# A change to a kernel

A Trainium2 kernel in Tile for eight cores. Each change is traced through the code before it is run; then its result is given, and at the end why.

## The inputs

From the reference program:

~~~python
D_MODEL = 1024
BATCH = 1
SEQ = 256
DEPTH = 1
A_HEADS = 8
A_HEAD_DIM = 64
A_WIDTH = A_HEADS * A_HEAD_DIM
MOBA_BLOCK = 256
MOBA_TOPK = 3
MOBA_QCHUNK = 128
M_HEADS = 4
M_HEAD_DIM = 128
M_WIDTH = M_HEADS * M_HEAD_DIM
M_CONV = 4
M_CHUNK = 64
N_EXPERTS = 32
TOP_K = 4
D_FF = 1024
SWIGLU_LIMIT = 7.0
SWIGLU_ALPHA = 1.702
MOE_BLOCK = 256
ROPE_THETA = 10000.0
EPS = 1e-6
NEG = -1e30
IN_SIZES = (A_WIDTH, A_WIDTH, A_WIDTH, M_WIDTH, M_WIDTH, M_WIDTH, M_WIDTH, M_HEADS, M_HEADS, D_MODEL, D_MODEL)
IN_SPLITS = tuple(sum(IN_SIZES[:i + 1]) for i in range(len(IN_SIZES) - 1))
IN_COLS = sum(IN_SIZES)
kernel_name = 'hybrid_moba_mlstm_moe_block'
_drawn_inputs = setup_float32
def setup_float32(seed: int = 0) -> dict:
    key = jax.random.key(0)
    ks = jax.random.split(key, 18)
    f32 = jnp.float32
    L = DEPTH
    def nrm(k, shape, scale):
        return jax.random.normal(k, shape, f32) * scale
    return {
        'x': nrm(ks[0], (BATCH, SEQ, D_MODEL), 1.0),
        'norm_mix_w': 1.0 + nrm(ks[1], (L, D_MODEL), 0.02),
        'w_in': nrm(ks[2], (L, D_MODEL, IN_COLS), D_MODEL ** -0.5),
        'm_conv_w': nrm(ks[3], (L, M_CONV, 2 * M_WIDTH), M_CONV ** -0.5),
        'm_conv_b': nrm(ks[4], (L, 2 * M_WIDTH), 0.01),
        'm_gate_bias': jnp.concatenate([nrm(ks[5], (L, M_HEADS), 0.1),
                                        3.0 + 3.0 * jax.random.uniform(ks[6], (L, M_HEADS), f32)], axis=-1),
        'm_head_norm_w': 1.0 + nrm(ks[7], (L, M_WIDTH), 0.02),
        'w_branch': nrm(ks[8], (L, A_WIDTH + M_WIDTH, D_MODEL), A_WIDTH ** -0.5),
        'w_out': nrm(ks[9], (L, D_MODEL, D_MODEL), D_MODEL ** -0.5),
        'norm_ffn_w': 1.0 + nrm(ks[10], (L, D_MODEL), 0.02),
        'w_router': nrm(ks[11], (L, D_MODEL, N_EXPERTS), D_MODEL ** -0.5),
        'b_router': nrm(ks[12], (L, N_EXPERTS), 0.01),
        'w_mlp1': nrm(ks[13], (L, N_EXPERTS, D_MODEL, 2 * D_FF), D_MODEL ** -0.5),
        'b_mlp1': nrm(ks[14], (L, N_EXPERTS, 2 * D_FF), 0.01),
        'w_mlp2': nrm(ks[15], (L, N_EXPERTS, D_FF, D_MODEL), D_FF ** -0.5),
        'b_mlp2': nrm(ks[16], (L, N_EXPERTS, D_MODEL), 0.01),
        'norm_final_w': 1.0 + nrm(ks[17], (D_MODEL,), 0.02),
    }
def setup_float32(seed=0):
    import zlib
    import numpy as np
    out = dict(_drawn_inputs(seed))
    spreads = {}
    factors = {'m_conv_b': 3.531,
     'm_head_norm_w': 2.82,
     'b_mlp1': 8.0,
     'b_mlp2': 8.0,
     'norm_final_w': 2.869}
    for name, (base, spread) in spreads.items():
        noise = np.random.default_rng([zlib.crc32(name.encode()), seed]).standard_normal(out[name].shape)
        drawn = base * np.exp(spread * noise) if base else spread * noise
        out[name] = __import__('jax').numpy.asarray(drawn.astype(out[name].dtype))
    for name, factor in factors.items():
        out[name] = (out[name] * factor).astype(out[name].dtype)
    return out
def setup_inputs():
    return {k: jnp.asarray(v).astype(jnp.bfloat16) for k, v in setup_float32(0).items()}
~~~

## The kernel

This version passes the check below. Parts that the changes do not touch are left out, as marked.

~~~python
import math
import numpy as np
import concourse.bass as bass
from concourse import mybir
from concourse.replica_groups import PhysicalAddress, get_dma_mask_from_physical, logical_to_physical_core_id
AXES = ("core_a", "core_b", "hbm")
GROUPS = [list(range(8))]
F32, BF, F16 = mybir.dt.float32, mybir.dt.bfloat16, mybir.dt.float16
I32, U32 = mybir.dt.int32, mybir.dt.uint32
ALU = mybir.AluOpType
ACT = mybir.ActivationFunctionType
AX = mybir.AxisListType
EPS = 1e-6
CAP = 64
DEPTH = 4
def input_shard_spec():
    return {
        "w_branch": (None, None, AXES),
        "w_out": (None, None, AXES),
        "w_router": (None, AXES, None),
        "w_mlp1": (None, AXES, None, None),
        "b_mlp1": (None, AXES, None),
        "w_mlp2": (None, AXES, None, None),
        "b_mlp2": (None, AXES, None),
    }
def _tables():
    inv = 10000.0 ** (-np.arange(0, 64, 2, dtype=np.float32) / 64)
    ang = np.arange(256, dtype=np.float32)[:, None] * inv[None, :]
    cs = np.zeros((128, 256), np.float16)
    cos, sin = np.cos(ang).T, np.sin(ang).T
    cs[0:32] = cs[32:64] = cos
    cs[64:96] = -sin
    cs[96:128] = sin
    return cs
def kernel(tc, ins, outs):
    nc = tc.nc
    V, S, G, T = nc.vector, nc.scalar, nc.gpsimd, nc.tensor
    x_d = ins["x"]
    w_in = ins["w_in"]
    w1_d, w2_d = ins["w_mlp1"], ins["w_mlp2"]
    cs_np = _tables()
    cs_d = nc.inline_tensor(cs_np, name="ropetab")
    S.preload_act_table_set("natural_log_exp_and_others")
    NB = 15
    wp = tc.alloc_tile_pool(name="wts", bufs=NB)
    cp = tc.alloc_tile_pool(name="cst", bufs=1)
    pp = tc.alloc_tile_pool(name="ps", bufs=8, space=bass.MemoryType.PSUM)
    mp = tc.alloc_tile_pool(name="mix", bufs=1)
    mx_pool = tc.alloc_tile_pool(name="mixa", bufs=1)
    def bank(name, dt=F32, parts=128):
        n = 512 if dt == F32 else 1024
        return pp.tile([128, n], dt, name=name, tag="b")
    nmr = mp.tile([128, 128], BF, name="nmr")
    V.memset(nmr[:], 0.0)
    S.dma_start(out=nmr[0:8, :], in_=ins["norm_mix_w"][0, :].rearrange("(k p) -> k p", p=128))
    x_sb = mx_pool.tile([128, 2, 1024], BF, name="x_sb")
    nc.sync.dma_start(out=x_sb[:, 0, :], in_=x_d[0, 0:128, :])
    S.dma_start(out=x_sb[:, 1, :], in_=x_d[0, 128:256, :])
    cs = mp.tile([128, 256], F16, name="cs")
    S.dma_start(out=cs[:], in_=cs_d[:, :])
    pid = nc.partition_id()
    half = pid % 2
    hm = pid // 2
    chunk_dmas = []
    SYNC = mybir.DependencyInfo(mybir.DependencyClass.Sync, mybir.DependencyReason.DATA)
    def bounded_by(d, n):
        if len(chunk_dmas) >= n:
            tc.add_manual_dep(d.ins, chunk_dmas[-n].ins.name, SYNC, reason="bounded load queue")
        chunk_dmas.append(d)
    gown = mp.tile([128, 8], BF, name="gown")
    nc.sync.dma_start(out=gown[:], in_=w_in[0, bass.ds(pid * 128, 128), 3584:3592])
    wreg = mp.tile([128, 8, 512], BF, name="wreg")
    for i in range(4):
        chunk_dmas.append(nc.sync.dma_start(
            out=wreg[:, 2 * i:2 * i + 2, :],
            in_=w_in[0, 256 * i:256 * i + 256, bass.ds(pid * 512, 512)].rearrange("(k p) c -> p k c", p=128)))
    wg = mp.tile([128, 8, 256], BF, name="wg")
    rowc = mp.tile([128, 128], BF, name="rowc")
    rows = cp.tile([128, 128], BF, name="rows")
    wu = cp.tile([128, 256], BF, name="wu")
# ... lines 81 to 84 left out
    epsc = cp.tile([128, 1], F32, name="epsc")
    V.memset(epsc[:], EPS)
    lc = cp.tile([128, 2], F32, name="lc")
    V.memset(lc[:, 0:1], 7.0)
    V.memset(lc[:, 1:2], 14.0)
    mhalf = cp.tile([128, 2], F32, name="mhalf")
    V.memset(mhalf[:], -0.5)
    one32 = cp.tile([128, 1], F32, name="one32")
    V.memset(one32[:], 1.0)
    def warm(n, w=2):
        b = bank("wm")
        for _ in range(n):
            T.matmul(b[:, 0:256 * w], lhsT=wu[:, 0:128], rhs=wu[:].unsqueeze(1).to_broadcast([128, w, 256]), start=True, stop=True)
    warm(12, 1)
    cw = ins["m_conv_w"]
    vi = mp.tile([128, 128], F32, name="vi")
    G.iota(vi[:], [[1, 128]], base=0, channel_multiplier=-1, allow_small_or_imprecise_dtypes=True)
    cb = mp.tile([1, 256], BF, name="cb")
    gb8 = mp.tile([128, 8], BF, name="gb8")
    for j in range(2):
        G.dma_start(out=rowc[4 * j:4 * j + 4, :], in_=cw[0, :, bass.ds(hm * 128 + 512 * j, 128)])
        G.dma_start(out=cb[:, 128 * j:128 * j + 128], in_=ins["m_conv_b"][0:1, bass.ds(hm * 128 + 512 * j, 128)])
    G.dma_start(out=gb8[:], in_=ins["m_gate_bias"][0, :].partition_broadcast(128))
    for i in range(2):
        bounded_by(nc.sync.dma_start(
            out=wg[:, 4 * i:4 * i + 4, :],
            in_=w_in[0, 512 * i:512 * i + 512, bass.ds(3592 + half * 1024 + hm * 256, 256)].rearrange("(k p) c -> p k c", p=128)), DEPTH)
    wb = mp.tile([128, 8, 128], BF, name="wb")
    for j in range(2):
        bounded_by(nc.sync.dma_start(out=wb[:, 4 * j:4 * j + 4, :], in_=ins["w_branch"][0, 512 * j:512 * j + 512, :].rearrange("(p r) c -> p r c", r=4)), DEPTH)
    wo = mp.tile([128, 8, 128], BF, name="wo")
    bounded_by(nc.sync.dma_start(out=wo[:], in_=ins["w_out"][0, :, :].rearrange("(p r) c -> p r c", r=8)), DEPTH + 2)
    quad = cp.tile([128, 128], F32, name="quad")
    iota64 = cp.tile([128, CAP], F16, name="iota64")
    G.iota(iota64[:], [[1, CAP]], base=0, channel_multiplier=0, allow_small_or_imprecise_dtypes=True)
    iota = iota64[:]
    xo = cp.tile([128, 2, 128], BF, name="xo")
    selt = cp.tile([128, 128], F16, name="selt")
    wf4 = cp.tile([128, 256], BF, name="wf4")
    wr = cp.tile([128, 32], BF, name="wr")
    brr = cp.tile([1, 32], BF, name="brr")
    ew = cp.tile([1, 8], F32, name="ew")
    ew_d = nc.inline_tensor(np.array([[1, 2, 4, 8, 16, 16, 16, 16]], np.float32), name="ewtab")
    own = cp.tile([128, 4], F32, name="own")
    own_d = nc.inline_tensor(np.arange(32, dtype=np.float32).reshape(8, 4), name="owntab")
    b2 = cp.tile([4, 1024], BF, name="b2")
    NL = len(chunk_dmas)
    def load_c(e, i, pool, bounded=True):
        t = pool.tile([128, 4096], BF, name="wt", tag="wt") if bounded else pool
# ... lines 134 to 158 left out
                bounded_by(d, DEPTH + 1 if n < 1 else DEPTH - 1 if n == 3 else DEPTH if n < 4 * NB - 4 else 2 * DEPTH if n < 4 * NB + 4 else 4 * DEPTH)
        return t
    order = [(e, i) for e in range(4) for i in range(6)]
    wch = {}
    for e, i in order[:NB]:
        wch[e, i] = load_c(e, i, wp)
    MS = tc.manual_schedule(engines={mybir.EngineType.PE, mybir.EngineType.Activation, mybir.EngineType.DVE, mybir.EngineType.SP})
    MS.__enter__()
    mean = mp.tile([128, 128], BF, name="mean")
    V.memset(mean[:], 1.0 / 128)
    ones32 = mp.tile([128, 128], F32, name="ones32")
    V.memset(ones32[:], 1.0)
    idf = cp.tile([128, 128], F16, name="idf")
    suf = cp.tile([128, 128], F16, name="suf")
    slf = mp.tile([128, 128], F16, name="slf")
    idb = cp.tile([128, 128], BF, name="idb")
    id16, su, sl = idf[:], suf[:], slf[:]
    V.tensor_scalar(idb[:], vi[:], 0.0, None, ALU.is_equal)
    V.tensor_scalar(id16, vi[:], 0.0, None, ALU.is_equal)
    V.tensor_scalar(su, vi[:], 0.5, None, ALU.is_ge)
    V.tensor_scalar(sl, vi[:], -0.5, None, ALU.is_lt)
    neg = mp.tile([128, 128], BF, name="neg")
    V.tensor_scalar(neg[:], su, -1e30, None, ALU.mult)
    def rsq(out, in_):
        ln = cp.tile(list(out.shape), F32, name="rsq_ln", tag=f"rsq{out.shape[1]}")
        S.activation(ln[:], in_, ACT.Ln, bias=epsc[0:out.shape[0], :])
        S.activation(out, ln[:], ACT.Exp, scale=-0.5)
    def rsq_pow(out, in_):
        G.tensor_tensor(out, in_, mhalf[:, 0:in_.shape[1]], ALU.pow)
    ss = mp.tile([128, 2], F32, name="ss")
    rr = mp.tile([128, 2], F32, name="rr")
    junk = mx_pool.tile([128, 1024], BF, name="junk")
    xnT = mp.tile([128, 8, 256], BF, name="xnT")
    coln = mp.tile([128, 8], F32, name="coln")
    colc = mp.tile([128, 8], F32, name="colc")
    diag = mp.tile([128, 8, 128], BF, name="diag")
    gbc = mp.tile([128, 2], F32, name="gbc")
    gw = mp.tile([128, 8, 2], BF, name="gw")
    diag32 = mp.tile([128, 2, 128], F32, name="diag32")
    rbc = mp.tile([128, 256], F32, name="rbc")
    SEL = mp.tile([128, 256], F16, name="SEL")
    for t in range(2):
        S.activation(junk[:], x_sb[:, t, :], ACT.Square, scale=1.0 / 32, accum_out=ss[:, t:t + 1])
    rsq(rr[:], ss[:])
    tps = {}
    gT = mp.tile([8, 128], BF, name="gT")
    gall = mp.tile([8, 8, 128], BF, name="gall")
    def flip_x(t, q):
        tp = bank("tp", BF)
        for k in range(4):
            T.transpose(tp[:, k * 128:(k + 1) * 128], x_sb[:, t, (4 * q + k) * 128:(4 * q + k + 1) * 128], idb[:])
        tps[t, q] = tp[:, 0:512].rearrange("p (k c) -> p k c", k=4)
    def evac_x(t, q):
        V.tensor_tensor(xnT[:, 4 * q:4 * q + 4, t * 128:(t + 1) * 128], tps[t, q],
                        coln[:, 4 * q:4 * q + 4].unsqueeze(2).to_broadcast([128, 4, 128]), ALU.mult)
    ncp = bank("ncp", BF)
    T.transpose(ncp[:, 0:128], nmr[:], idb[:])
    V.tensor_copy(coln[:], ncp[:, 0:8])
    for t in range(2):
        for q in range(2):
            flip_x(t, q)
    gtp = bank("gtp", BF)
    T.transpose(gtp[0:8, 0:128], gown[:], idb[:])
    S.copy(gT[:], gtp[0:8, 0:128])
    snd = mp.tile([128, 8, 256], F16, name="snd")
    rcv = mp.tile([128, 8, 256], F16, name="rcv")
    first = tc.collective(replica_groups=GROUPS, shared_outs=[gall[:], rcv[:]], sems=2)
    c = first.__enter__()
    inc = c.remote_dma_broadcast_einops(gall[:], gT[:], remote_sem=c.sems[0], repeat="R p f -> S p R f")
    c.wait_inc(c.sems[0], inc, acquire=[gall[:]])
    for q in range(2):
        for t in range(2):
            evac_x(t, q)
    for t in range(2):
        V.tensor_scalar(diag32[:, t, :], vi[:], 0.0, rr[:, t:t + 1], ALU.is_equal, ALU.mult)
    V.tensor_copy(xo[:], x_sb[:, :, bass.ds(pid * 128, 128)])
    mx_pool.release()
    lp = tc.alloc_tile_pool(name="mixb", bufs=1, reuse_waits="tile")
    def proj(out, lhs):
        for k in range(8):
            T.matmul(out, lhsT=lhs(k), rhs=xnT[:, k, :], start=k == 0, stop=k == 7)
    for at, lo, n in ((0, 0, 64), (64, 32, 32), (96, 0, 32), (192, 0, 64)):
        V.tensor_copy(SEL[:, at:at + n], idf[:, bass.ds(half * 64 + lo, n)])
    V.tensor_copy(SEL[:, 128:192], idf[:, bass.ds(64 - half * 64, 64)])
    fold = mp.tile([128, 128], F16, name="fold")
    V.tensor_copy(fold[:], id16)
    for q in range(2):
        o = fold[:, 64 - 64 * q:128 - 64 * q]
        V.tensor_tensor(o, o, id16[:, 64 * q:64 * q + 64], ALU.add)
    for j in range(2):
        V.tensor_copy(gbc[:, j:j + 1], gb8[:, bass.ds(hm + 4 * j, 1)])
    rp = bank("rp")
    pb = [bank(f"pb{b}") for b in range(4)]
    for kq in range(4):
        if kq == 2:
            for t in range(2):
                T.matmul(rp[:, t * 128:t * 128 + 128], lhsT=ones32[:], rhs=diag32[:, t, :], start=True, stop=True)
            S.copy(rbc[:], rp[:, 0:256])
            cc = bank("cc", BF)
            T.transpose(cc[:, 0:128], rowc[:], idb[:])
        for b in range(4):
            for k in (2 * kq, 2 * kq + 1):
                T.matmul(pb[b][:, 0:256], lhsT=wreg[:, k, 128 * b:128 * b + 128], rhs=xnT[:, k, :], start=k == 0, stop=k == 7)
    def taps(js):
        for j in js:
            V.tensor_scalar(diag[:, j, :], idb[:], colc[:, j:j + 1], None, ALU.mult)
    V.tensor_copy(colc[:], cc[:, 0:8])
    taps(range(4))
    for b in range(4):
        V.tensor_tensor(snd[:, 2 * b, :], pb[b][:, 0:256], rbc[:], ALU.mult)
        S.copy(snd[:, 2 * b + 1, :], snd[:, 2 * b, :])
    g8p = bank("g8p", BF)
    for k in range(8):
        T.transpose(g8p[:, 8 * k:8 * k + 8], gall[:, k, :], idb[0:8, 0:8])
    g8 = g8p[:, 0:64].rearrange("p (k c) -> p k c", k=8)
    for j in range(2):
        V.tensor_copy(gw[:, :, j:j + 1], g8[:, :, bass.ds(hm + 4 * j, 1)])
    inc = c.remote_dma_broadcast_einops(rcv[:], snd[:], remote_sem=c.sems[1], rearrange="R p S f -> S p R f")
    c.wait_inc(c.sems[1], inc, acquire=[rcv[:]])
    first.__exit__(None, None, None)
    def mt(name, n=256, dt=F32, parts=128):
        return lp.tile([parts, n], dt, name=name)
    G.dma_start(out=rows[80:81, 64:128], in_=ins["m_head_norm_w"][0:1, bass.ds(pid * 64, 64)])
    G.dma_start(out=rows[8:16, :], in_=ins["norm_ffn_w"][0, :].rearrange("(k p) -> k p", p=128))
    G.dma_start(out=rows[81:82, :], in_=ins["norm_ffn_w"][0:1, bass.ds(pid * 128, 128)])
    G.dma_start(out=rows[16:80, :], in_=ins["b_mlp1"][0, :, :].rearrange("e (b p) -> (e b) p", p=128))
    wfr = mp.tile([1, 1024], BF, name="wfr")
    G.dma_start(out=wfr[:], in_=ins["norm_final_w"][:].rearrange("(a b) -> a b", a=1))
    vj = mp.tile([128, 32], I32, name="vj")
    G.iota(vj[:], [[1, 32]], base=256, channel_multiplier=-2, allow_small_or_imprecise_dtypes=True)
    G.dma_start(out=wr[:], in_=ins["w_router"][0, :, :])
    G.dma_start(out=brr[:], in_=ins["b_router"][0:1, :])
    G.dma_start(out=ew[:], in_=ew_d[:, :])
    G.dma_start(out=own[:], in_=own_d[bass.ds(pid, 1), :].partition_broadcast(128))
    G.dma_start(out=b2[:], in_=ins["b_mlp2"][0, :, :])
    fz, iz = bank("gf")[:, 0:256], bank("gi")[:, 0:256]
    for j in range(2):
        proj((fz, iz)[j], lambda k: gw[:, k, 1 - j:2 - j].to_broadcast([128, 128]))
    cps = bank("cps", BF)
    T.transpose(cps[:, 0:128], rows[:], idb[:])
    ggp = bank("ggp")
    for j in range(2):
        proj(ggp[:, 256 * j:256 * j + 256], lambda k: wg[:, k, 128 * j:128 * j + 128])
    fa, fm, ac = mt("fa"), mt("fm"), mt("ac")
    fzs, izs = fm, ac
    fe = fl = fa
    V.tensor_tensor(fzs[:], fz, rbc[:], ALU.mult)
    S.activation(fa[:], fzs[:], ACT.Abs, bias=gbc[:, 1:2])
    S.activation(fe[:], fa[:], ACT.Exp, scale=-1.0)
    S.activation(fl[:], fe[:], ACT.Ln, bias=one32[:])
    S.preload_act_table_set("exp_and_others")
    ge = mt("ge", 512)
    ggf = ge
    mga = lp.tile([128, 8, 256], F16, name="mga")
    S.copy(ggf[:], ggp[:])
    gsd = mga[:, 0:2, :]
    grv = mga[:, 2, :]
    for j in range(2):
        G.tensor_tensor(gsd[:, j, :], ggf[:, 256 * j:256 * j + 256], rbc[:], ALU.mult)
    with tc.collective(replica_groups=GROUPS, shared_outs=[grv], sems=2) as c:
        passed = c.remote_sem_update_broadcast(c.sems[1]).ins
        for arm in tc.SwitchCoreId([mybir.EngineType.Pool]):
            node = arm.node_id_4
            me, peer = [logical_to_physical_core_id(q, node, trn_type="TRN2") for q in (arm.logical, arm.logical ^ 1)]
            to = PhysicalAddress.from_phys(peer, node_id=node)
            free = get_dma_mask_from_physical(me, peer)
            mask = sum(1 << q for q in [q for q in range(16) if free >> q & 1][:8])
            c.remote_dma(grv, gsd[:, 1 - arm.logical % 2, :], remote_sem=c.sems[0], pid=to.pnc, routing_id=to.rid, dma_engine_mask=mask)
        c.wait_inc(c.sems[0], 8, acquire=[grv])
        c.wait_inc(c.sems[1], passed.remote_sem_inc(), acquire=[grv])
    taps(range(4, 8))
    V.tensor_scalar(fm[:], fzs[:], gbc[:, 1:2], 0.0, ALU.add, ALU.min)
    V.tensor_tensor(izs[:], iz, rbc[:], ALU.mult)
    bc, mc = mt("bc"), mt("mc")
    V.tensor_tensor_scan(bc[:], fm[:], fl[:], 0.0, ALU.add, ALU.subtract)
    V.scalar_tensor_tensor(ac[:], izs[:], gbc[:, 0:1], bc[:], ALU.add, ALU.subtract)
    V.tensor_tensor_scan(mc[:], ac[:], ac[:], 0.0, ALU.max, ALU.max)
    acol = mt("acol", 2)
    aj = mt("aj", 128)
    for t in range(2):
        V.scalar_tensor_tensor(aj[:], id16, 1.0, ac[:, t * 128:(t + 1) * 128], ALU.mult, ALU.mult, accum_out=acol[:, t:t + 1])
    tq, tk, kk = mt("tq", 256, F16), mt("tk", 256, F16), mt("kk", 256, F16)
    mx = mt("mx", 256)
    for t in range(2):
        V.scalar_tensor_tensor(mx[:, t * 128:(t + 1) * 128], sl, 1e30, mc[:, t * 128:(t + 1) * 128], ALU.mult, ALU.add)
    en = mt("en")
    bm = dd = en
    V.tensor_tensor(bm[:], bc[:], mc[:], ALU.add)
    wt = mt("wt_", 384)
    cols = cp.tile([128, 128], F32, name="cols")
    V.tensor_copy(cols[:], cps[:, 0:128])
    z = bank("z")
    for j in range(2):
        lo, hi = j * 256, j * 256 + 256
        T.matmul(z[:, lo:hi], lhsT=cb[0:1, j * 128:(j + 1) * 128], rhs=ones[0:1, :], start=True, stop=False)
        for sh in range(4):
            T.matmul(z[:, lo + sh:hi], lhsT=diag[:, j * 4 + 3 - sh, :], rhs=rcv[:, 3 + j, 0:256 - sh], start=False, stop=sh == 3)
    qk = bank("qk")
    for j in range(2):
        T.matmul(qk[:, 256 * j:256 * j + 256], lhsT=SEL[:, 0:128], rhs=rcv[:, j, :], start=True, stop=True)
    op_ = bank("op_")
    T.matmul(op_[64:128, 0:256], lhsT=SEL[:, 0:64], rhs=rcv[:, 6, :], start=True, stop=True, tile_position=(0, 64))
    ze = mt("ze", 512)
    zq = mt("zq", 512, F16)
    S.activation(ze[:], z[:], ACT.Tanh, scale=0.5)
    oe = mt("oe")
    ohf = oe[64:128, :]
    S.activation(ohf, op_[64:128, 0:256], ACT.Tanh, scale=0.5)
    S.activation(wt[:, 0:128], mx[:, 0:128], ACT.Exp, bias=acol[:, 0:1], scale=-1.0)
    S.activation(wt[:, 128:256], mc[:, 128:256], ACT.Exp, bias=acol[:, 0:1], scale=-1.0)
    S.activation(wt[:, 256:384], mx[:, 128:256], ACT.Exp, bias=acol[:, 1:2], scale=-1.0)
    S.activation(en[:], bm[:], ACT.Exp, scale=-1.0)
    V.tensor_tensor(tk[:], qk[:, 256:512], cs[:], ALU.mult)
    V.scalar_tensor_tensor(zq[:], ze[:], 1.0, z[:], ALU.add, ALU.mult)
    V.tensor_tensor(tq[:], qk[:, 0:256], cs[:], ALU.mult)
    vp = bank("vp")
    v_sb = lp.tile([128, 2, 192], F16, name="v_sb")
    for t in range(2):
        for r, lo, n, at in ((2, 0, 64, 0), (5, 128, 128, 64)):
            T.matmul(vp[:, t * 192 + at:t * 192 + at + n], lhsT=rcv[:, r, t * 128:(t + 1) * 128], rhs=SEL[:, lo:lo + n], start=True, stop=True)
    S.copy(v_sb[:], vp[:, 0:384].rearrange("p (t c) -> p t c", t=2))
    kkp = bank("kkp")
    T.matmul(kkp[:, 0:256], lhsT=fold[:], rhs=tk[:], start=True, stop=True)
    S.copy(kk[:], kkp[:, 0:256])
    sp = bank("sp")
    T.matmul(sp[:, 0:256], lhsT=zq[:, 256:384], rhs=zq[:, 0:256], start=True, stop=True)
    T.matmul(sp[:, 256:384], lhsT=zq[:, 384:512], rhs=zq[:, 128:256], start=True, stop=True)
    cw_t = mt("cw_t", 384, F16)
    V.scalar_tensor_tensor(cw_t[:], sp[:, 0:384], 0.25 * 128.0 ** -0.5, wt[:], ALU.mult, ALU.mult)
    sc = bank("sc")
    T.matmul(sc[:, 0:128], lhsT=idb[:], rhs=neg[:], start=True, stop=False)
    T.matmul(sc[:, 256:384], lhsT=idb[:], rhs=neg[:], start=False, stop=False)
    T.matmul(sc[:, 0:128], lhsT=tq[:, 0:128], rhs=kk[:, 0:128], start=False, stop=False)
    T.matmul(sc[:, 128:256], lhsT=tq[:, 128:256], rhs=kk[:, 0:128], start=False, stop=False)
    T.matmul(sc[:, 256:384], lhsT=tq[:, 128:256], rhs=kk[:, 128:256], start=False, stop=True)
    den, num = bank("den")[:, 0:256], bank("num")[:, 0:256]
    T.matmul(num, lhsT=v_sb[:, 0, 64:192], rhs=cw_t[:, 0:256], start=True, stop=False)
    T.matmul(num[:, 128:256], lhsT=v_sb[:, 1, 64:192], rhs=cw_t[:, 256:384], start=False, stop=True)
    T.matmul(den, lhsT=ones[:, 0:128], rhs=cw_t[:, 0:256], start=True, stop=False)
    T.matmul(den[:, 128:256], lhsT=ones[:, 0:128], rhs=cw_t[:, 256:384], start=False, stop=True)
    smx, snb, sm, srs = mt("smx", 2), mt("snb", 2), mt("sm", 2), mt("srs", 2)
    pe, pn = mt("pe", 384), mt("pn", 384, F16)
    ysnd = lp.tile([128, 256], F16, name="ysnd")
    hsq, hr, hg = mt("hsq", 256, BF), mt("hr"), mt("hg")
    pT = mt("pT", 384, F16)
    wq4 = lp.tile([128, 1], F32, name="wq4")
    V.tensor_scalar(wq4[64:128, :], cols[64:128, 80:81], 0.25, None, ALU.mult)
    V.tensor_scalar(ohf, ohf, 1.0, wq4[64:128, :], ALU.add, ALU.mult)
    S.activation(hsq[:], num, ACT.Square)
    V.tensor_reduce(smx[:, 0:1], sc[:, 0:128], AX.X, ALU.max)
    V.tensor_reduce(smx[:, 1:2], sc[:, 128:384], AX.X, ALU.max)
    V.tensor_scalar(snb[:], smx[:], -0.125, None, ALU.mult)
    V.scalar_tensor_tensor(dd[:], den, -1.0, en[:], ALU.mult, ALU.max)
    V.tensor_tensor(dd[:], dd[:], den, ALU.max)
    S.activation(pe[:, 0:128], sc[:, 0:128], ACT.Exp, bias=snb[:, 0:1], scale=0.125, accum_out=sm[:, 0:1])
    S.activation(pe[:, 128:384], sc[:, 128:384], ACT.Exp, bias=snb[:, 1:2], scale=0.125, accum_out=sm[:, 1:2])
    S.activation(dd[:], dd[:], ACT.Square, scale=math.sqrt(EPS))
    S.preload_act_table_set("natural_log_exp_and_others")
    msp = bank("msp")
    T.matmul(msp[:, 0:256], lhsT=mean[:], rhs=hsq[:], start=True, stop=True)
    V.tensor_tensor(hg[64:128, :], num[64:128, :], ohf, ALU.mult)
    V.reciprocal(srs[:], sm[:])
    V.tensor_scalar(pn[:, 0:128], pe[:, 0:128], srs[:, 0:1], None, ALU.mult)
    V.tensor_scalar(pn[:, 128:384], pe[:, 128:384], srs[:, 1:2], None, ALU.mult)
    V.tensor_tensor(hr[:], dd[:], msp[:, 0:256], ALU.add)
    ptp = bank("ptp", F16)
    for j in range(3):
        T.transpose(ptp[:, j * 128:(j + 1) * 128], pn[:, j * 128:(j + 1) * 128], id16)
    V.tensor_copy(pT[:], ptp[:, 0:384])
    S.activation(hr[:], hr[:], ACT.Ln)
    S.activation(hr[:], hr[:], ACT.Exp, scale=-0.5)
    yap = bank("yap")
    T.matmul(yap[0:64, 0:256], lhsT=v_sb[:, 0, 0:64], rhs=pT[:, 0:256], start=True, stop=False)
    T.matmul(yap[0:64, 128:256], lhsT=v_sb[:, 1, 0:64], rhs=pT[:, 256:384], start=False, stop=True)
    S.mul(ysnd[0:64, :], yap[0:64, 0:256], 0.5)
    V.tensor_tensor(ysnd[64:128, :], hg[64:128, :], hr[64:128, :], ALU.mult)
    gd = ge
    yall = lp.tile([128, 8, 256], F16, name="yall")
    def gather(dst, src, **kw):
        with tc.collective(replica_groups=GROUPS, shared_outs=[dst], sems=1) as c:
            inc = c.remote_dma_broadcast_einops(dst, src, remote_sem=c.sems[0], **kw)
            c.wait_inc(c.sems[0], inc, acquire=[dst])
    hb = [yall[:, 4 * j:4 * j + 4, :] for j in range(2)]
    with tc.collective(replica_groups=GROUPS, shared_outs=hb, sems=2) as c:
        incs = [c.remote_dma_broadcast_einops(hb[j], ysnd[64 * j:64 * j + 64, :], remote_sem=c.sems[j], repeat="R (i j) f -> S (R i) j f", sizes={"j": 4}) for j in range(2)]
        for j in range(2):
            c.wait_inc(c.sems[j], incs[j], acquire=[hb[j]])
    S.preload_act_table_set("exp_and_others")
    gv = ge[:].rearrange("p (j c) -> p j c", j=2)
    S.activation(gv[:, bass.ds(half, 1), :], gsd[:, bass.ds(half, 1), :], ACT.Tanh, scale=0.5)
    S.activation(gv[:, bass.ds(1 - half, 1), :], grv.unsqueeze(1), ACT.Tanh, scale=0.5)
    xops = bank("xops", BF)
    for t in range(2):
        T.transpose(xops[:, t * 128:(t + 1) * 128], xo[:, t, :], idb[:])
    xoT = mp.tile([128, 256], BF, name="xoT")
    V.tensor_copy(xoT[:], xops[:, 0:256])
    wrs = cp.tile([128, 32], F32, name="wrs")
    V.tensor_scalar(wrs[:], wr[:], cols[:, 81:82], None, ALU.mult)
    brp = bank("brp")
    T.matmul(brp[:, 0:32], lhsT=ones[0:1, 0:128], rhs=brr[:], start=True, stop=True)
    wfp = bank("wfp")
    for j in range(4):
        T.matmul(wfp[32 * j:32 * j + 32, 0:256], lhsT=ones[0:1, 0:32], rhs=wfr[0:1, 256 * j:256 * j + 256], start=True, stop=True, tile_position=(0, 32 * j))
    S.copy(wf4[:], wfp[:, 0:256])
    br = cp.tile([128, 32], F32, name="br")
    V.tensor_copy(br[:], brp[:, 0:32])
    pa, pm = bank("pa"), bank("pm")
    for j, o in enumerate((pa, pm)):
        for r in range(4):
            T.matmul(o[:, 0:256], lhsT=wb[:, 4 * j + r, :], rhs=yall[:, 4 * j + r, :], start=r == 0, stop=r == 3)
    m1, m2, mg = fm, bc, mt("mg", 256, F16)
    V.scalar_tensor_tensor(m1[:], gd[:, 0:256], 1.0, pa[:, 0:256], ALU.add, ALU.mult)
    V.scalar_tensor_tensor(m2[:], gd[:, 256:512], 1.0, pm[:, 0:256], ALU.add, ALU.mult)
    V.tensor_tensor(mg[:], m1[:], m2[:], ALU.add)
    gather(mga[:], mg[:], repeat="R (i j) f -> S (R i) j f", sizes={"j": 8})
    warm(34, 1)
    hTp = bank("hTp")
    for r in range(8):
        T.matmul(hTp[:, 0:256], lhsT=wo[:, r, :], rhs=mga[:, r, :], start=r == 0, stop=r == 7)
    hT = mc
    V.tensor_tensor(hT[:], hTp[:, 0:256], xoT[:], ALU.add)
    hop = [bank("hop0"), bank("hop1")]
    pay = lp.tile([128, 194], F32, name="pay")
    payf = pay[:, 128:194]
    payh = pay[:, 0:128].bitcast(F16)
    hj = ac
    for t in range(2):
        T.matmul(hop[t][:, 0:128], lhsT=idb[:], rhs=xo[:, t, :], start=True, stop=False)
        for r in range(8):
            T.matmul(hop[t][:, 0:128], lhsT=mga[:, r, t * 128:(t + 1) * 128], rhs=wo[:, r, :], start=False, stop=r == 7)
    up = bank("up")
    for t in range(2):
        T.matmul(up[:, t * 32:(t + 1) * 32], lhsT=hT[:, t * 128:(t + 1) * 128], rhs=wrs[:], start=True, stop=True)
    warm(50, 1)
    S.activation(hj[:, 0:128], hop[0][:, 0:128], ACT.Square, scale=1.0 / 32, accum_out=payf[:, 64:65])
    V.tensor_copy(payh[:, 128:256], hop[1][:, 0:128])
    S.copy(payh[:, 0:128], hop[0][:, 0:128])
    V.tensor_copy(payf[:, 0:64], up[:, 0:64])
    S.activation(hj[:, 128:256], hop[1][:, 0:128], ACT.Square, scale=1.0 / 32, accum_out=payf[:, 65:66])
    at = mt("at", 2)
    V.tensor_scalar(vj[:], vj[:], 31, None, ALU.bitwise_and)
# ... lines 500 to 506 left out
    pall = cp.tile([128, 8, 194], F32, name="pall")
# ... lines 508 to 511 left out
    ep = tc.alloc_tile_pool(name="moe", bufs=1)
    NB2 = 3
    wq = tc.alloc_tile_pool(name="wts2", bufs=NB2, reuse_waits="tile")
    for e, i in order[NB:NB + 1]:
        wch[e, i] = load_c(e, i, wq)
    def et(name, n, dt=F32, **kw):
        return ep.tile([128, n], dt, name=name, **kw)
# ... lines 519 to 523 left out
    lg = ep.tile([128, 2, 32], F32, name="lg")
    tv = ep.tile([128, 2, 8], F32, name="tv")
    ti = ep.tile([128, 2, 8], U32, name="ti")
# ... lines 527 to 532 left out
    gsub = ep.tile([128, 2, 4], F32, name="gsub")
    V.tensor_tensor(gsub[:], tv[:, :, 0:4], tv[:, :, 0:1].to_broadcast([128, 2, 4]), ALU.subtract)
    gex = ep.tile([128, 2, 4], F32, name="gex")
    S.activation(gex[:], gsub[:], ACT.Exp)
    eq = ep.tile([128, 2, 4, 4], F32, name="eq")
    V.tensor_tensor(
        eq[:], ti[:, :, 0:4].unsqueeze(2).to_broadcast([128, 2, 4, 4]),
        own[:].unsqueeze(1).unsqueeze(3).to_broadcast([128, 2, 4, 4]), ALU.is_equal)
    mskh = ep.tile([128, 8], F16, name="mskh")
    with nc.allow_low_precision("zero-one mask"):
        V.tensor_reduce(mskh[:], eq[:].rearrange("p t e j -> p (t e) j"), AX.X, ALU.add)
    pos = bank("pos")
# ... lines 545 to 549 left out
    pm_ = ep.tile([128, 8], F32, name="pm_")
    V.tensor_scalar(pm_[:], mskh[:], -1024.0, 1024.0, ALU.mult, ALU.add)
    posm = ep.tile([128, 8], F32, name="posm")
    V.tensor_tensor(posm[:], pos[:, 0:8], pm_[:], ALU.add)
    posb = [posm]
    for blk in range(1, 4):
        pb_ = ep.tile([128, 8], F32, name=f"posb{blk}")
        G.tensor_scalar(pb_[:], posm[:], float(-CAP * blk), None, ALU.add)
        posb.append(pb_)
    def onehot0():
        P = ep.tile([128, 2, 4, CAP], F16, name="P", tag="P4")
        oh = ep.tile([128, 2, 4, CAP], F16, name="oh", tag="oh4")
        for t in range(2):
            V.tensor_tensor(oh[:, t], iota.unsqueeze(1).to_broadcast([128, 4, CAP]),
                            posm[:, t * 4:t * 4 + 4].unsqueeze(2).to_broadcast([128, 4, CAP]), ALU.is_equal)
        S.mul(P[:, 0], oh[:, 0], r2[:, 0:1])
        V.tensor_scalar(P[:, 1], oh[:, 1], r2[:, 1:2], None, ALU.mult)
        return oh, P
    def onehot(es, blk):
        ne = len(es)
        P = ep.tile([128, 2, ne, CAP], F16, name="P", tag=f"P{ne}")
        oh = ep.tile([128, 2, ne, CAP], F16, name="oh", tag=f"oh{ne}")
        shp = [128, ne, CAP]
        for t in range(2):
            pc = posb[blk][:, t * 4 + es[0]:t * 4 + es[0] + ne].unsqueeze(2).to_broadcast(shp)
            V.tensor_tensor(oh[:, t], iota.unsqueeze(1).to_broadcast(shp), pc, ALU.is_equal)
            V.tensor_scalar(P[:, t], oh[:, t], r2[:, t:t + 1], None, ALU.mult)
        return oh, P
    evac = []
    def pick(P, ne, mid=None):
        xg = ep.tile([128, 8, ne * CAP], F16, name="xg", tag=f"xg{ne}")
        per = 2 if ne == 4 else 8
        for k0 in range(0, 8, per):
# ... lines 583 to 588 left out
            if k0 & per:
                for k in range(per):
                    S.mul(xg[:, k0 + k, :], bv[:, k, :], cols[:, 8 + k0 + k:9 + k0 + k])
            else:
                evac.append(V.tensor_tensor(xg[:, k0:k0 + per, :], bv, cols[:, 8 + k0:8 + k0 + per].unsqueeze(2).to_broadcast([128, per, ne * CAP]), ALU.mult))
            if mid is not None and k0 == per:
                mid()
        return xg
    def gated(oh, es):
        ne = len(es)
        Pg = ep.tile([128, 2, ne, 2, CAP], BF, name="Pg", tag=f"Pg{ne}")
        for t in range(2):
            gc = gow[:, t * 4 + es[0]:t * 4 + es[0] + ne].unsqueeze(2).to_broadcast([128, ne, CAP])
            for d in range(2):
                V.tensor_tensor(Pg[:, t, :, d, :], oh[:, t], gc, ALU.mult)
        return Pg
    def flip(oh, es, pgt=None, Pg=None):
# ... lines 606 to 608 left out
        if pgt is None:
            pgt = ep.tile([128, ne, 256], BF, name="pgt", tag=f"pgt{ne}", bufs=2)
        pb = bank("pgp", BF)
        for i in range(ne):
            for t in range(2):
                o = i * 256 + t * 128
                T.transpose(pb[:, o:o + 128], Pg[:, t, i, :, :], idb[:])
        S.copy(pgt[:], pb[:, 0:ne * 256])
        return pgt
    cth, cs2 = ep.tile([1, 4], F32, name="cth"), ep.tile([1, 2], F32, name="cs2")
    for i in range(2):
        V.scalar_tensor_tensor(cth[:], pos[0:1, 8:12], CAP * (1 + i) + 0.5, ew[:, 4 * i:4 * i + 4], ALU.is_ge, ALU.mult, accum_out=cs2[:, i:i + 1])
    case = ep.tile([1, 1], I32, name="case")
    V.tensor_scalar(case[:], cs2[:, 0:1], cs2[:, 1:2], 16.0, ALU.add, ALU.min)
    engs = [mybir.EngineType.PE, mybir.EngineType.Activation, mybir.EngineType.DVE, mybir.EngineType.SP]
    idx = {}
    def look():
        cv = nc.values_load(case[0:1, 0:1], engines=engs, min_val=0, max_val=16)
        idx.update({e: cv for e in engs})
        tc.switch_hint({e: cv for e in engs[:3]}, 17, label="moe")
# ... lines 629 to 636 left out
    ggt = ep.tile([128, 2, 4], F32, name="ggt")
    V.tensor_tensor(ggt[:], gex[:], grc[:].unsqueeze(2).to_broadcast([128, 2, 4]), ALU.mult)
    geq = ep.tile([128, 2, 4, 4], F32, name="geq")
# ... lines 640 to 642 left out
    gob = ep.tile([128, 8], BF, name="gob")
    V.tensor_copy(gob[:], gow[:])
    def gate_mm(hb, b, k, w, rhs, start, stop):
        T.matmul(hb[b // 8][:, (b % 8) * CAP:(b % 8 + 1) * CAP], lhsT=w[k // 2][:, k % 2, b * 128:(b + 1) * 128],
                 rhs=rhs, start=start and b % 8 == 0, stop=stop and b % 8 == 7)
    def bias(e, lo, n):
        c = 16 + e * 16 + lo
        return cols[:, c:c + n].unsqueeze(2).to_broadcast([128, n, CAP])
    def mlp1(e, xg, col, w, a=None):
        return swiglu(e, up_mm(xg, col, w), a)
    def up_mm(xg, col, w):
        hb = [bank("hg_"), bank("hl_")]
        for b0 in (0, 8):
            for k in range(8):
                for b in range(b0, b0 + 8):
                    gate_mm(hb, b, k, w, xg[:, k, col:col + CAP], k == 0, k == 7)
        return hb
    def swiglu(e, hb, a=None):
        return glu(*halves(e, hb), a)
    def halves(e, hb, store=None):
        if store is None:
            g = ep.tile([128, 8, CAP], F16, name="g", tag="g")[:]
            l = ep.tile([128, 8, CAP], F16, name="l", tag="l")[:]
            gx = ep.tile([128, 8, CAP], F32, name="gx", tag="gx")[:]
# ... lines 667 to 670 left out
        V.tensor_scalar(g, g, 7.0, None, ALU.min)
        S.activation(gx, g, ACT.Tanh, scale=0.851)
        V.tensor_tensor(l, hv[1], bias(e, 8, 8), ALU.add)
        return g, l, gx
    ORDER = mybir.DependencyInfo(mybir.DependencyClass.NoSync, mybir.DependencyReason.SCHED_ONLY)
    def glu(g, l, gx, a=None, after=None):
        if a is None:
            a = ep.tile([128, 8, CAP], F16, name="a", tag="a", bufs=2)
        ops = [V.tensor_scalar(l, l, 7.0, -7.0, ALU.min, ALU.max)]
        ops.append(V.scalar_tensor_tensor(g, gx, 1.0, g, ALU.add, ALU.mult))
        if after is not None:
            for o in ops:
                tc.add_manual_dep(o.ins, after.ins.name, ORDER, reason="dispatch first")
        V.scalar_tensor_tensor(a[:], l, 1.0, g, ALU.add, ALU.mult)
        return a
    def mlp2(e, a, w, ye=None):
        return halve(down_mm(a, w), ye)
    def down_mm(a, w):
        yb = bank("yb")
        for k in range(8):
            for h in range(2):
                T.matmul(yb[h * 64:h * 64 + 64, :], lhsT=a[:, k, :], rhs=w(k, h),
                         start=k == 0, stop=k == 7, tile_position=(0, 64 * h))
        return yb
    def halve(yb, ye=None):
        if ye is None:
            ye = ep.tile([128, 512], BF, name="ye", tag="ye", bufs=2)
        S.mul(ye[:], yb[:], 0.5)
        return ye
    pgt4 = ep.tile([128, 4, 256], BF, name="pgt4")
# ... lines 701 to 703 left out
    gts = ep.tile([4, 256], BF, name="gts")
    def gate_rows():
        gt = bank("gt", BF)
        for t in range(2):
            T.transpose(gt[0:4, t * 128:t * 128 + 128], gob[:, 4 * t:4 * t + 4], idb[:])
        S.copy(gts[:], gt[0:4, 0:256])
    def gated_bias():
        for i in range(4):
            T.matmul(yp[i][:], lhsT=gts[:, i // 2::2], rhs=b2[:, i % 2 * 512:i % 2 * 512 + 512], start=True, stop=False)
    ylast = ep.tile([128, 512], BF, name="ylast")
    def scatter(ye, pg, i, last=False):
        for t in range(2):
            for h in range(2):
                T.matmul(yp[t * 2 + h][:], lhsT=pg[h * 64:h * 64 + 64, i, t::2], rhs=ye[h * 64:h * 64 + 64, :],
                         start=False, stop=last and h == 1, tile_position=(64 * h, 0))
    def w1(wc, e):
        return [wc[e, i] for i in range(4)]
    def w2(wc, e):
        if e < 3:
            return lambda k, h: wc[e, 4 + k // 4][:, k % 4, h * 512:h * 512 + 512]
        return lambda k, h: wc[e, 4 + h][:, k, :]
# ... lines 725 to 728 left out
    fall = ep.tile([128, 8, 256], BF, name="fall")
# ... lines 730 to 732 left out
    a2 = ep.tile([128, 8, CAP], F16, name="a2")
    ye0 = mlp2(0, a0, w2(wch, 0))
    yex = ep.tile([128, 512], BF, name="yex")
    pgx = ep.tile([128, 1, 256], BF, name="pgx")
    MS.__exit__(None, None, None)
    for arm in tc.Switch(idx, 17, hint="moe"):
        blocks = [1 + (arm >> e & 1) if arm < 16 else 4 for e in range(4)]
        jobs = [(e, blk) for e in range(4) for blk in range(1, blocks[e])] + [(2, 0)]
        wc = dict(wch)
        def more():
            for e, i in order[NB + NB2:]:
                wc[e, i] = load_c(e, i, wch[0, i], bounded=False)
        def stage1(e, blk, pgt=None, first=False):
            if blk == 0:
                return e, mlp1(e, xg, e * CAP, w1(wc, e), a2), None, e
            oh_, P_ = hot if first else onehot([e], blk)
            pg_ = gated(oh_, [e])
            xg_ = pick(P_, 1)
            pgt_ = flip(oh_, [e], pgt, pg_)
            if first:
                scatter(ye0, pgt4, 0)
                a1.append(glu(*h1, after=evac[-1]))
            return e, mlp1(e, xg_, 0, w1(wc, e)), pgt_, 0
        def retire(e, a, pg, i):
            ye = mlp2(e, a, w2(wc, e), yex if pg is pgx else None)
            if pg is not pgx:
                scatter(ye, pg, i)
        hot = onehot([jobs[0][0]], jobs[0][1]) if len(jobs) > 1 else None
        gated_bias()
        if hot is None:
            S.copy(pgx[:], pgt4[:, 1:2, :])
            st = (1, glu(*h1), pgx, 0)
            scatter(ye0, pgt4, 0)
# ... lines 766 to 783 left out
    PIECES = ((0, 512), (512, 256), (768, 256))
    ysb = [ep.tile([128, 2 * n], BF, name=f"ysb{c}") for c, n in PIECES]
    yrc = [ep.tile([128, 2 * n], BF, name=f"yrc{c}") for c, n in PIECES]
    MS = tc.manual_schedule(engines={mybir.EngineType.PE, mybir.EngineType.Activation, mybir.EngineType.DVE})
# ... lines 788 to 790 left out
    ysp = [ep.tile([128, 512], BF, name=f"ysp{t}") for t in range(2)]
    alast = ep.tile([128, 8, CAP], F16, name="alast")
# ... lines 793 to 797 left out
    def up3(b0, k):
        for b in range(b0, b0 + 8):
            o = hg3[:, b * CAP:(b + 1) * CAP] if b < 8 else hl3[(b - 8) // 4][:, b % 4 * CAP:(b % 4 + 1) * CAP]
            T.matmul(o, lhsT=w3[k // 2][:, k % 2, b * 128:(b + 1) * 128], rhs=xg[:, k, 3 * CAP:4 * CAP],
                     start=False, stop=k == 7 and b in (7, 11, 15))
    for k in range(6):
        up3(0, k)
        if k == 0:
            scatter(ylast, pgt4, 2, last=True)
            V.tensor_copy(ysp[0][:], yp[1][:])
            S.copy(ysp[1][:], yp[3][:])
        up3(8, k)
        if k > 4:
# ... lines 811 to 814 left out
    g3 = ep.tile([128, 8, CAP], F16, name="g", tag="g")
    t3 = ep.tile([128, 8, CAP], F32, name="gx", tag="gx")
    l3 = [ep.tile([128, 4, CAP], F32, name=f"l3{i}") for i in range(2)]
# ... lines 818 to 820 left out
    for q in HALF:
        V.tensor_scalar(g3[:, q], hv3[:, q], 7.0, None, ALU.min)
        S.activation(t3[:, q], g3[:, q], ACT.Tanh, scale=0.851)
    S.activation(l3[0][:], lv3[1], ACT.Relu, bias=lc[:, 0:1], scale=-1.0)
    S.activation(l3[0][:], l3[0][:], ACT.Relu, bias=lc[:, 1:2], scale=-1.0)
    V.scalar_tensor_tensor(g3[:, la], t3[:, la], 1.0, g3[:, la], ALU.add, ALU.mult)
    V.scalar_tensor_tensor(g3[:, lb], t3[:, lb], 1.0, g3[:, lb], ALU.add, ALU.mult)
# ... lines 828 to 836 left out
    def second(c, n, ks):
        if c not in yt:
            yt[c] = bank("yt")
        w, o = wl[c // 512], c % 512
        for k in ks:
            h = k % 2
            T.matmul(yt[c][h * 64:h * 64 + 64, 0:n], lhsT=alast[:, k, :], rhs=w[:, k, o:o + n],
                     start=k < 2, stop=k >= 6, tile_position=(0, 64 * h))
        if ks[-1] == 7:
            ye = ep.tile([128, n], BF, name=f"yt{c}")
            S.mul(ye[:], yt[c][:, 0:n], 0.5)
            return ye
    def base(c, n, o, shared):
        for t in range(2):
            T.matmul(o[t], lhsT=idb[:], rhs=ysp[t][:, c - 512:c - 512 + n], start=not (shared and t), stop=False)
    def third(ys, ye, shared=False):
        for t in range(2):
            T.matmul(ys[t], lhsT=pgt4[:, 3, t::2], rhs=ye[:], start=False, stop=bool(t) or not shared)
# ... lines 855 to 875 left out
    V.tensor_copy(dC[:, 0, :], oC[0])
    S.copy(dC[:, 1, :], oC[1])
    S.preload_act_table_set("natural_log_exp_and_others")
    with tc.collective(replica_groups=GROUPS, shared_outs=[r[:] for r in yrc], sems=3) as c:
        incs = [c.remote_dma_broadcast_einops(r[:], y[:], remote_sem=q, rearrange="R (S i) f -> S (R i) f") for r, y, q in zip(yrc, ysb, c.sems)]
        for r, q, v in zip(yrc, c.sems, incs):
            c.wait_inc(q, v, acquire=[r[:]])
    for (c, n), r in zip(PIECES, yrc):
        for t in range(2):
# ... lines 885 to 888 left out
    fj, fss, fr = et("fj", 256), et("fss", 1), et("fr", 1)
    S.activation(fj[:], yb[:, 0:256], ACT.Square, scale=1.0 / 32, accum_out=fss[:])
    fsp = bank("fsp")
    T.matmul(fsp[:, 0:1], lhsT=quad[:], rhs=fss[:], start=True, stop=True)
# ... lines 893 to 895 left out
    fo = ep.tile([128, 256], BF, name="fo")
    V.tensor_scalar(fo[:], fw[:], fr[:], None, ALU.mult)
    hs = [slice(a, b) for a, b in ((0, 16), (16, 32), (32, 64), (64, 96), (96, 112), (112, 128))]
    with tc.collective(replica_groups=GROUPS, shared_outs=[fall[p] for p in hs], sems=6) as c:
        incs = [c.remote_dma_broadcast_einops(fall[p], fo[p], remote_sem=q, repeat="R p f -> S p R f") for p, q in zip(hs, c.sems)]
        for p, q, v in zip(hs, c.sems, incs):
            c.wait_inc(q, v, acquire=[fall[p]])
    ov_ = outs[0][0, :, :].rearrange("(r q) (j c) -> j q r c", r=8, j=4)
    for n, p in enumerate(hs):
# ... lines 905 to 912 left out
~~~

## The check

Each version is built for the chip and then run in the instruction-level simulator with its race detector on. The run must end, and the outputs must be finite and agree with the reference within bounds. A version can fail by a data race, a semaphore race, a deadlock, NaN or inf, wrong values, a read of memory that it has not written, or a refusal by the build. The simulator fills memory that was never written with NaN and refuses most reads of bytes that still belong to an earlier tile. Tile gives a tile its slot at its first write; tiles of one tag take their slots in the order in which the code first writes them, while other ready work may be reordered; a deadlock over slots is found when the kernel is built.

## Change 1, to the kernel above

~~~diff
--- before.py
+++ after.py
@@ -264,15 +264,16 @@
             V.tensor_scalar(diag[:, j, :], idb[:], colc[:, j:j + 1], None, ALU.mult)
     V.tensor_copy(colc[:], cc[:, 0:8])
     taps(range(4))
-    for b in range(4):
-        V.tensor_tensor(snd[:, 2 * b, :], pb[b][:, 0:256], rbc[:], ALU.mult)
-        S.copy(snd[:, 2 * b + 1, :], snd[:, 2 * b, :])
     g8p = bank("g8p", BF)
     for k in range(8):
         T.transpose(g8p[:, 8 * k:8 * k + 8], gall[:, k, :], idb[0:8, 0:8])
     g8 = g8p[:, 0:64].rearrange("p (k c) -> p k c", k=8)
-    for j in range(2):
-        V.tensor_copy(gw[:, :, j:j + 1], g8[:, :, bass.ds(hm + 4 * j, 1)])
+    for b in range(4):
+        if b == 3:
+            for j in range(2):
+                V.tensor_copy(gw[:, :, j:j + 1], g8[:, :, bass.ds(hm + 4 * j, 1)])
+        V.tensor_tensor(snd[:, 2 * b, :], pb[b][:, 0:256], rbc[:], ALU.mult)
+        S.copy(snd[:, 2 * b + 1, :], snd[:, 2 * b, :])
     inc = c.remote_dma_broadcast_einops(rcv[:], snd[:], remote_sem=c.sems[1], rearrange="R p S f -> S p R f")
     c.wait_inc(c.sems[1], inc, acquire=[rcv[:]])
     first.__exit__(None, None, None)
@@ -297,8 +298,9 @@
     cps = bank("cps", BF)
     T.transpose(cps[:, 0:128], rows[:], idb[:])
     ggp = bank("ggp")
-    for j in range(2):
+    def gproj(j):
         proj(ggp[:, 256 * j:256 * j + 256], lambda k: wg[:, k, 128 * j:128 * j + 128])
+    gproj(0)
     fa, fm, ac = mt("fa"), mt("fm"), mt("ac")
     fzs, izs = fm, ac
     fe = fl = fa
@@ -310,22 +312,6 @@
     ge = mt("ge", 512)
     ggf = ge
     mga = lp.tile([128, 8, 256], F16, name="mga")
-    S.copy(ggf[:], ggp[:])
-    gsd = mga[:, 0:2, :]
-    grv = mga[:, 2, :]
-    for j in range(2):
-        G.tensor_tensor(gsd[:, j, :], ggf[:, 256 * j:256 * j + 256], rbc[:], ALU.mult)
-    with tc.collective(replica_groups=GROUPS, shared_outs=[grv], sems=2) as c:
-        passed = c.remote_sem_update_broadcast(c.sems[1]).ins
-        for arm in tc.SwitchCoreId([mybir.EngineType.Pool]):
-            node = arm.node_id_4
-            me, peer = [logical_to_physical_core_id(q, node, trn_type="TRN2") for q in (arm.logical, arm.logical ^ 1)]
-            to = PhysicalAddress.from_phys(peer, node_id=node)
-            free = get_dma_mask_from_physical(me, peer)
-            mask = sum(1 << q for q in [q for q in range(16) if free >> q & 1][:8])
-            c.remote_dma(grv, gsd[:, 1 - arm.logical % 2, :], remote_sem=c.sems[0], pid=to.pnc, routing_id=to.rid, dma_engine_mask=mask)
-        c.wait_inc(c.sems[0], 8, acquire=[grv])
-        c.wait_inc(c.sems[1], passed.remote_sem_inc(), acquire=[grv])
     taps(range(4, 8))
     V.tensor_scalar(fm[:], fzs[:], gbc[:, 1:2], 0.0, ALU.add, ALU.min)
     V.tensor_tensor(izs[:], iz, rbc[:], ALU.mult)
@@ -343,10 +329,8 @@
         V.scalar_tensor_tensor(mx[:, t * 128:(t + 1) * 128], sl, 1e30, mc[:, t * 128:(t + 1) * 128], ALU.mult, ALU.add)
     en = mt("en")
     bm = dd = en
-    V.tensor_tensor(bm[:], bc[:], mc[:], ALU.add)
     wt = mt("wt_", 384)
     cols = cp.tile([128, 128], F32, name="cols")
-    V.tensor_copy(cols[:], cps[:, 0:128])
     z = bank("z")
     for j in range(2):
         lo, hi = j * 256, j * 256 + 256
@@ -367,9 +351,9 @@
     S.activation(wt[:, 0:128], mx[:, 0:128], ACT.Exp, bias=acol[:, 0:1], scale=-1.0)
     S.activation(wt[:, 128:256], mc[:, 128:256], ACT.Exp, bias=acol[:, 0:1], scale=-1.0)
     S.activation(wt[:, 256:384], mx[:, 128:256], ACT.Exp, bias=acol[:, 1:2], scale=-1.0)
-    S.activation(en[:], bm[:], ACT.Exp, scale=-1.0)
     V.tensor_tensor(tk[:], qk[:, 256:512], cs[:], ALU.mult)
     V.scalar_tensor_tensor(zq[:], ze[:], 1.0, z[:], ALU.add, ALU.mult)
+    V.tensor_tensor(bm[:], bc[:], mc[:], ALU.add)
     V.tensor_tensor(tq[:], qk[:, 0:256], cs[:], ALU.mult)
     vp = bank("vp")
     v_sb = lp.tile([128, 2, 192], F16, name="v_sb")
@@ -379,12 +363,31 @@
     S.copy(v_sb[:], vp[:, 0:384].rearrange("p (t c) -> p t c", t=2))
     kkp = bank("kkp")
     T.matmul(kkp[:, 0:256], lhsT=fold[:], rhs=tk[:], start=True, stop=True)
+    gproj(1)
     S.copy(kk[:], kkp[:, 0:256])
+    S.activation(en[:], bm[:], ACT.Exp, scale=-1.0)
     sp = bank("sp")
     T.matmul(sp[:, 0:256], lhsT=zq[:, 256:384], rhs=zq[:, 0:256], start=True, stop=True)
     T.matmul(sp[:, 256:384], lhsT=zq[:, 384:512], rhs=zq[:, 128:256], start=True, stop=True)
     cw_t = mt("cw_t", 384, F16)
     V.scalar_tensor_tensor(cw_t[:], sp[:, 0:384], 0.25 * 128.0 ** -0.5, wt[:], ALU.mult, ALU.mult)
+    V.tensor_copy(cols[:], cps[:, 0:128])
+    S.copy(ggf[:], ggp[:])
+    gsd = mga[:, 0:2, :]
+    grv = mga[:, 2, :]
+    for j in range(2):
+        G.tensor_tensor(gsd[:, j, :], ggf[:, 256 * j:256 * j + 256], rbc[:], ALU.mult)
+    with tc.collective(replica_groups=GROUPS, shared_outs=[grv], sems=2) as c:
+        passed = c.remote_sem_update_broadcast(c.sems[1]).ins
+        for arm in tc.SwitchCoreId([mybir.EngineType.Pool]):
+            node = arm.node_id_4
+            me, peer = [logical_to_physical_core_id(q, node, trn_type="TRN2") for q in (arm.logical, arm.logical ^ 1)]
+            to = PhysicalAddress.from_phys(peer, node_id=node)
+            free = get_dma_mask_from_physical(me, peer)
+            mask = sum(1 << q for q in [q for q in range(16) if free >> q & 1][:8])
+            c.remote_dma(grv, gsd[:, 1 - arm.logical % 2, :], remote_sem=c.sems[0], pid=to.pnc, routing_id=to.rid, dma_engine_mask=mask)
+        c.wait_inc(c.sems[0], 8, acquire=[grv])
+        c.wait_inc(c.sems[1], passed.remote_sem_inc(), acquire=[grv])
     sc = bank("sc")
     T.matmul(sc[:, 0:128], lhsT=idb[:], rhs=neg[:], start=True, stop=False)
     T.matmul(sc[:, 256:384], lhsT=idb[:], rhs=neg[:], start=False, stop=False)
~~~

### Trace

1. Hunks in diff order.
 - Hunk 1: the `g8p` transposes precede the `snd` loop in the text; the two DVE copies into `gw` go before trip b=3. Touches `g8p`, `gall`, `gw`, `pb[3]`, `snd`.
 - Hunk 2: `gproj(j)` is defined and only `gproj(0)` is issued (`ggp` columns 0:256).
 - Hunk 3: the `ggf` copy, `gsd`, `grv` and the pair exchange with two semaphores leave this place.
 - Hunk 4: `bm` and the copy `cps` to `cols` leave this place.
 - Hunk 5: Exp into `en` leaves; `bm` is now written after `zq`.
 - Hunk 6: `gproj(1)` after `kkp`, Exp of `bm` after `kk`, then `cols`, `ggf`, `gsd` and the exchange after `cw_t`.

2. Hunk 1, DVE order: `snd` rows 0, 2, 4, then `gw` j=0,1, then row 6. The `gw` copies wait for `g8p`, which waits for `gall` from all cores. Can that wait depend on `snd`? `gall` is sent from `gT`, written by `S.copy(gT[:], gtp[0:8, 0:128])` before this loop; the broadcast reads nothing of `snd`. Every core sends it before needing `gw`, so no cycle between cores forms. The broadcast of `snd` still follows trip 3, and row 7 is copied from row 6 after its write. PE order (pb matmuls, then `g8p`) is unchanged.

3. Banks around `g8p`. The tag "b" has 8 slots. Sequence: ncp, four tp, gtp, rp, pb0..3, cc, g8p. Live at `g8p`: rp, pb0..3, cc, itself at most, or 7 with gtp. The fourth tp, eight places back, is read by `evac_x` earlier on DVE. `g8p` gets a slot even with no `snd` trip done.

4. Banks in the main part, where lifetimes grow. First writes: gf, gi, cps, ggp, z, qk, op_, vp, kkp, sp, sc, den, num. Up to vp there are 8 tiles; their predecessors end with the `snd` and `gw` reads, none of which need these banks. kkp is the ninth: gf ends at `V.tensor_tensor(fzs[:], fz, ...)`, gi at `izs`, both ahead of `tk` on DVE. At kkp, cps, ggp, z, qk, op_, vp and kkp make 7; sp reads `zq`, so z has ended by then and sp makes 7 again.
 Does sc find a slot? z ends at `zq`, qk at `tq`, op_ at the Tanh, vp at `v_sb`; each needs only earlier PE work. Under strict rotation sc takes cps, freed by `V.tensor_copy(cols...)` after `cw_t`, which needs sp, already ahead of sc on PE. den would take ggp, freed by `S.copy(ggf...)`, which needs `gproj(1)`, also ahead. No cycle under either allocation rule.

5. `ggp` as two groups. `gproj(0)` runs k=0..7 on columns 0:256 and stops; `gproj(1)` starts with `start=True` much later. Does the second start spoil the first half? The Trainium skill's page on PSUM says that `first_mm` clears written-bits over the bank, not data, and the first group accumulates no more. Nobody reads `ggp` between, so no engine pair meets in the bank. `S.copy(ggf[:], ggp[:])` follows both halves. `j` is the function's parameter, so the lambda picks the right columns. `wg` and `xnT` are in `mp`, with no printed write between.

6. Engine orders after the move. ACT: Tanh z, Tanh op_, three Exp, `v_sb`, `kk`, `en`, `ggf`. DVE: `tk`, `zq`, `bm`, `tq`, `cw_t`, `cols`. PE: vp, kkp, gproj(1), sp, sc. `kk` needs kkp, which needs `tk`; `en` needs `bm`, ahead of `cw_t`; sp needs `zq`; all edges point to earlier items. Does anything read `en` before its Exp? Its first reader is `dd` with `en[:]`, after `den`, later in the text. `bc` and `mc` are reused only as `m2` and `hT`, later still. Exp, Tanh and copy stay between the two table preloads, so the set suits.

7. `cols` readers: `wq4`, `wrs`, `bias`, `pick`. The earliest, `V.tensor_scalar(wq4[64:128, :], cols[64:128, 80:81], ...)`, stands after the new copy. This closes too.

8. The exchange. `gsd` and `grv` are named before the two Tanh into `gv` read them. `ge` first gets `ggf`, Pool reads it, then `gv` overwrites it in that order. Are waits lost? The same two waits, 8 on `sems[0]` and `passed.remote_sem_inc()` on `sems[1]`, move as a block, and collectives keep the order first, grv, hb, gather. The work ahead of the exchange needs nothing from `grv`, so a later exchange makes no cycle between cores. Pool operands are `ggf` and `rbc` in SBUF, legal for Pool. `mga` is first written later; shape and pool stay, so space is unchanged.

9. Weighing. No fault was found. The riskiest change is the long hold of `cps` and `ggp`; the `cols` and `ggf` copies before `sc` close it. A smaller residue is the builder's handling of the moved collective, whose block is intact. The forecast is that the version passes.

Verdict before the run: it passes the check (chance of passing: 86 in 100).

### Result

The version passed the check.

## Why change 1 passed

A near version read memory that it had not written, or went out of bounds:

~~~text
concourse.bass_interp.WorkerFailure: Worker process crashed during simulation: 1 (exit code 1), 2 (exit code 1), 3 (exit code 1), 4 (exit code 1), 5 (exit code 1), 6 (exit code 1), 7 (exit code 1), 8 (exit code 1)
Worker 1 raised RuntimeError: Attempt to read data for sbuf tensor en_494 (id: 89) accessed memory that's uninitialized
(The other workers' errors are in this exception's `raised`, and on stderr.)
~~~

From that version to this one:

~~~diff
--- before.py
+++ after.py
@@ -352,5 +352,4 @@
     S.activation(wt[:, 128:256], mc[:, 128:256], ACT.Exp, bias=acol[:, 0:1], scale=-1.0)
     S.activation(wt[:, 256:384], mx[:, 128:256], ACT.Exp, bias=acol[:, 1:2], scale=-1.0)
-    S.activation(en[:], bm[:], ACT.Exp, scale=-1.0)
     V.tensor_tensor(tk[:], qk[:, 256:512], cs[:], ALU.mult)
     V.scalar_tensor_tensor(zq[:], ze[:], 1.0, z[:], ALU.add, ALU.mult)
@@ -367,4 +366,5 @@
     gproj(1)
     S.copy(kk[:], kkp[:, 0:256])
+    S.activation(en[:], bm[:], ACT.Exp, scale=-1.0)
     sp = bank("sp")
     T.matmul(sp[:, 0:256], lhsT=zq[:, 256:384], rhs=zq[:, 0:256], start=True, stop=True)
~~~

`bm = dd = en` makes the Exp an in-place update of one buffer, and the change moves that buffer's only earlier writer, `V.tensor_tensor(bm[:], bc[:], mc[:], ALU.add)`, down past `zq`. The easiest break is therefore the reader, `S.activation(en[:], bm[:], ACT.Exp, scale=-1.0)`. It now stands after `S.copy(kk[:], kkp[:, 0:256])`, below the add, so the dependency is a read after a write and ACT waits for DVE.

The near version keeps the Exp after the three `wt` activations, above the add. The dependency is taken from the order in which the code issues accesses, so no writer exists yet for that read. All eight workers crashed. Worker 1's message names `en_494` as uninitialized, and the differing lines move only this Exp. The deciding rule is from the code (the alias and the order of the two lines) together with the message.

The later readers are safe too: `dd` takes `en[:]` only after `den`. The longer hold on banks also ends in time: `cols` and `ggf` are copied before `sc` and `num` in the code, and their producers stand ahead on PE. The exchange moves whole, with both waits, ahead of the Tanh that reads `grv`.

On a chip. No chip run of this version is shown, and a pass in the simulator leaves that open.

The trace in hindsight. The forecast was right. Step 6 decided it: "`en` needs `bm`, ahead of `cw_t`". It never says that both names are one buffer, and step 9 ranks the banks as riskiest instead.

Step 3 is false in "rp, pb0..3, cc": `rp` is first written at `kq == 2`, after all four `pb`. It is also false in "or 7 with gtp": rp, four pb, cc and g8p are already 7, so gtp makes 8, which still fits.

Step 4 is false in "den would take ggp": `num` is written first, so under strict rotation it takes ggp's bank and `den` takes z's. The pass settles the doubts over banks and the moved collective for the build and simulator.

To carry over. When a write is moved down past other work, list every read of that buffer under all its aliases (here `bm`, `dd` and `en`) and check that each read still follows the write in the code, an in-place activation included.
